# A change to a kernel

A Trainium2 kernel in raw Bass. Each change is traced through the code before it is run; then its result is given, and at the end why.

## The inputs

From the reference program:

~~~python
D_MODEL = 1024
BATCH = 1
SEQ = 512
DEPTH = 2
NORM_EPS = 1e-6
D_FF = 2816
D_MIX = D_MODEL
MLA_HEADS = 8
MLA_NOPE_DIM = 64
MLA_ROPE_DIM = 32
MLA_V_DIM = 64
MLA_QK_DIM = MLA_NOPE_DIM + MLA_ROPE_DIM
MLA_Q_RANK = 256
MLA_KV_RANK = 128
MLA_WIDTH = MLA_HEADS * MLA_V_DIM
ROPE_THETA = 10000.0
Q_BLOCK = 128
CONV_WIDTH = D_MIX // 4
CONV_KERNEL = 31
HY_WIDTH = D_MIX - MLA_WIDTH - CONV_WIDTH
HY_ORDER = 2
HY_SHORT_KERNEL = 3
HY_EMB_DIM = 33
HY_FILTER_DIM = 64
HY_FAST_DECAY_PCT = 0.3
HY_SLOW_DECAY_PCT = 1.5
HY_DECAY_TARGET = 1e-2
HY_FILTER_OUT = HY_ORDER * 2 * HY_WIDTH
IN_MLA_Q = MLA_Q_RANK
IN_MLA_KV = MLA_KV_RANK
IN_MLA_KPE = MLA_ROPE_DIM
IN_CONV = 2 * CONV_WIDTH
IN_HY = (HY_ORDER + 1) * HY_WIDTH
OFF_Q = 0
OFF_KV = OFF_Q + IN_MLA_Q
OFF_KPE = OFF_KV + IN_MLA_KV
OFF_CONV = OFF_KPE + IN_MLA_KPE
OFF_HY = OFF_CONV + IN_CONV
IN_COLS = OFF_HY + IN_HY
DEPTH_2 = 1
MEM_LEN = 256
HEAD_DIM = 64
NSA_HEADS = 16
NSA_KV_GROUPS = 4
CMP_LEN = 32
CMP_STRIDE = 16
def setup_inputs(seed=0):
    out = dict(first_inputs(seed))
    for name, value in second_inputs(seed + 1).items():
        if name != "x":
            out[name + "_2"] = value
    return out
def setup_inputs(seed=0):
    import zlib
    import numpy as np
    out = dict(_drawn_inputs(seed))
    spreads = {}
    factors = {'conv_ln_b': 2.895,
     'hy_filt_freq': 5.54,
     'g_mix_2': 3.128,
     'cmp_pos_k_2': 64.0,
     'cmp_pos_v_2': 64.0,
     'b_rg_a_2': 33.855,
     'b_rg_i_2': 8.0,
     'g_mem_2': 8.0,
     'g_mlp_2': 10.204,
     'g_final_2': 8.065,
     'conv_b_2': 3.632}
    for name, (base, spread) in spreads.items():
        noise = np.random.default_rng([zlib.crc32(name.encode()), seed]).standard_normal(out[name].shape)
        drawn = base * np.exp(spread * noise) if base else spread * noise
        out[name] = __import__('jax').numpy.asarray(drawn.astype(out[name].dtype))
    for name, factor in factors.items():
        out[name] = (out[name] * factor).astype(out[name].dtype)
    return out
~~~

## The kernel

This version passes the check below. Parts that the changes do not touch are left out, as marked.

~~~python
import itertools
import math
from contextlib import ExitStack
import numpy as np
import concourse.bass as bass
from concourse import mybir
F32 = mybir.dt.float32
F32R = mybir.dt.float32r
I32 = mybir.dt.int32
ALU = mybir.AluOpType
ACT = mybir.ActivationFunctionType
AX = mybir.AxisListType
P = 128
T = 512
# ... lines 15 to 19 left out
DEPTH = 2
# ... lines 21 to 24 left out
TAPS = 31
# ... lines 26 to 34 left out
XHEADS = 4
PARTS2 = (12, 12, 8)
BLOCKS2 = (("gm2", 8), ("k", 4), ("q", 8), ("v", 4), ("g", 1), ("c", 4), ("gm0", 8))
BESIDE = [b for p in range(8) for b in [("gm0", p)] + ([("q", p + 1)] if p < 7 else []) + [("gm2", p)]]
STEPS1 = ((8, 8, 8), (12, 8))
W_IN = (0, 2, 1, 3) + tuple(range(4, 14))
CHUNKS = [c for p in range(8) for c in ((4, 8, 8, 4) if p < 7 else (4, 8, 4, 0))]
FIRST = [sum(CHUNKS[0:s]) for s in range(len(CHUNKS) + 1)]
RING = 4
SPLIT = 2
PIECES = 4
SLOT = 12 * P
MAGIC = 1.5 * 2.0 ** 23
TWO_PI = (6.28125, 1.93500518798828125e-3, 3.0199159819567e-7)
NEG = -1e30
FLOOR = -1e29
LAYER_COLS = [("g_ffn1", 8), ("g_mix", 8), ("g_q", 2), ("g_kv", 1), ("conv_w", 2 * TAPS), ("conv_b", 2),
              ("ln_g", 2), ("ln_b", 2), ("short_w", 18), ("short_b", 6), ("fb", 3), ("freq", 1),
              ("hy_d", 4), ("g_out", 8), ("g_ffn2", 8)]
# ... lines 54 to 59 stand in the diff
        for name, n in LAYER_COLS:
            places[name, layer] = at
            at += n
    for name, n in LAST_COLS:
        places[name] = at
        at += n
    return places, at
def stream():
    first = {8: 0, 10: 0, 12: 0}
    out = []
    def add(k, n):
        out.append((k, first[k], n))
        first[k] += n
    def ffn(parts, per):
        for part in parts:
            add(8, per * part)
            add(part, 8)
    for _ in range(DEPTH):
        ffn(PARTS, 2)
# ... lines 79 to 86 left out
    for name, count in BLOCKS2:
        at[name] = first[8]
        first[8] += count
# ... lines 90 to 100 left out
    before = FIRST[s - 1] if s else 0
# ... lines 102 to 104 left out
class Walk:
    def __init__(self):
        self.n = self.m = self.aux = self.sq = self.norm = self.full = self.split = 0
        self.tables = self.hid = self.rope = self.unit = self.part = self.item = self.vec = self.act = self.loads = self.sums = self.gate = 0
# ... lines 109 to 121 left out
def build(nc, d):
# ... lines 123 to 125 left out
    with ctx:
# ... lines 127 to 129 left out
        K1 = 1024
        KB2 = T * 4
        X_AT, U_AT, RING_AT = 0, 16 * K1, 48 * K1
        H_AT = 96 * K1
# ... lines 134 to 157 left out
        mx, nb, sums, e0, ri = (place(name, [P, 8, 8], F32, at + 1536 + 256 * k)
                                for k, name in enumerate(("mx", "nb", "sums", "e0", "ri")))
        weighed, inverse = mx[:, 0, :], nb[:, 0, :]
        mxc, sumc, ric, floors = (place(name, [P, 8], F32, at + 1536 + 5 * 256 + 32 * k)
                                  for k, name in enumerate(("mxc", "sumc", "ric", "floors")))
        assert at + 1536 + 5 * 256 + 4 * 32 <= 175 * K1
        R_AT = 175 * K1
        def mid(name, shape, at, dt=F32):
            return place(name, shape, dt, at)
        hm_q = mid("hm_q", [P, 4, T], H_AT)
        a_in = mid("a_in", [P, 2, T], R_AT + 8 * K1)
        g_sig = mid("g_sig", [P, 2, T], R_AT + 12 * K1)
        y_mla = mid("y_mla", [P, 4, T], R_AT + 8 * K1)
        tails = place("tails", [P, 8, SLOT], F32, RING_AT)[:, :, KC * P:SLOT]
        hy, y_conv = tails[:, 0:6, :], tails[:, 6:8, :]
        PADW = T + TAPS - 1
        conv_pad = mid("conv_pad", [P, 2, PADW], H_AT + 8 * K1)
        f_w4 = mid("f_w4", [HYF, 1024], R_AT)
        decay = [mid(f"decay{i}", [P, T], R_AT + (4 + 10 * i) * K1) for i in range(2)]
        f_h = [mid(f"f_h{i}", [HYF, T], R_AT + (6 + 2 * i) * K1) for i in range(2)]
        f_n = mid("f_n", [P, T], R_AT + 10 * K1)
        f_a = mid("f_a", [P, T], R_AT + 12 * K1)
        f_sum = mid("f_sum", [P, 2, 2, HYC], R_AT + 8 * K1)
        f_front = mid("f_front", [P, 2, HYC], R_AT + 12 * K1)
        f_z = mid("f_z", [EMB, T], R_AT + 16 * K1)
        f_w1 = mid("f_w1", [EMB, HYF], R_AT + 18 * K1)
        f_w23 = mid("f_w23", [HYF, 2, HYF], R_AT + 18 * K1 + 256)
        fsum = mid("fsum", [P, TB, 2, HYC], R_AT + 16 * K1)
        fdif = mid("fdif", [P, TB, 2, HYC], R_AT + 24 * K1)
        dft = mid("dft", [P, 2, 2, 2, T // 2], R_AT)
        spec = mid("spec", [P, 2, 2, 2, 2, HYC], R_AT + 16 * K1)
        odds = [mid(f"odds{i}", [P, T], H_AT + 12 * K1 + 512 + 2 * i * K1) for i in range(2)]
        idft = mid("idft", [P, 2, 2, T], U_AT + 8 * K1)
        idft0 = [mid(f"idft0{j}", [P, 2, T], TMP_AT + (4 + 5 * j) * KB2) for j in range(2)]
        v_tok = mid("v_tok", [P, TB, HYC], H_AT + 24 * K1)
        v_pm = mid("v_pm", [P, 2, 2, HYC], H_AT + 28 * K1)
        y_pm = mid("y_pm", [P, 2, 2, HYC], H_AT + 32 * K1)
        prod = mid("prod", [P, 2, 2, HYC], H_AT + 16 * K1 + 512)
        y_spec = mid("y_spec", [P, 2, 2, 2, HYC], H_AT + 40 * K1)
        odds1 = [odds[0], mid("odds_last", [P, T], R_AT + 14 * K1)]
        v_tok1 = mid("v_tok1", [P, TB, HYC], U_AT + 28 * K1)
        v_pm1 = mid("v_pm1", [P, 2, 2, HYC], U_AT + 16 * K1)
        prod1 = mid("prod1", [P, 2, 2, HYC], U_AT + 20 * K1)
        y_spec1 = mid("y_spec1", [P, 2, 2, 2, HYC], U_AT + 24 * K1)
        y_pm1 = hy[:, 0:2, :].rearrange("p s (h c) -> p s h c", h=2)
        HYENA = ((odds, v_tok, v_pm, prod, y_pm, y_spec), (odds1, v_tok1, v_pm1, prod1, y_pm1, y_spec1))
        qn, kvn = hm_q[:, 0:2, :], hm_q[:, 2:3, :]
        q_all = mid("q_all", [P, HEADS, T], H_AT + 16 * K1)
        k_all = mid("k_all", [P, HEADS, T], H_AT + 32 * K1)
        v_all = mid("v_all", [P, TB, T], U_AT)
# ... lines 208 to 213 stand in the diff
        w_ra = mid("w_ra", [P, 2, KC, P], H_AT)
        xc = [mid(f"xc{i}", [P, T], H_AT + (8 + 2 * i) * K1) for i in range(2)]
        kx = mid("kx", [P, 2, MEM], H_AT + 12 * K1)
        vx = mid("vx", [P, 2, MEM], H_AT + 14 * K1)
        rs, sqt, gm1, rw, ra, rh = (mid(name, [P, T], H_AT + (16 + 2 * i) * K1)
                                    for i, name in enumerate(("rs", "sqt", "gm1", "rw", "ra", "rh")))
        lamt = mid("lamt", [P, 8, KC], H_AT + 28 * K1)
        mem_t = mid("mem_t", [P, KC, MEM], R_AT + 20 * K1)
        mem_sq = mid("mem_sq", [P, KC, MEM], H_AT + 29 * K1)
        mem_hi = mid("mem_hi", [P, KC, MEM], H_AT + 29 * K1, F32R)
        mem_lo = mid("mem_lo", [P, KC, MEM], H_AT + 37 * K1, F32R)
        qx = mid("qx", [P, 2, T], R_AT + 16 * K1)
        ox = mid("ox", [P, 2, T], R_AT + 28 * K1)
        w_xo = mid("w_xo", [P, 2, D], R_AT + 20 * K1)
        gm2 = sg[1]
        prob_x = [mid(f"prob_x{i}", [P, MEM], TMP_AT + 4 * KB2 + i * MEM * 4) for i in range(6)]
        ptx = [mid(f"ptx{i}", [P, 4, P], H_AT + (40 + 2 * i) * K1) for i in range(2)]
        q2 = mid("q2", [P, KC, T], H_AT)
# ... lines 232 to 235 left out
        c_blk = mid("c_blk", [P, 16, GROUPS, NCMP], R_AT + 20 * K1)
# ... lines 237 to 262 left out
        def sem(name):
            return ctx.enter_context(nc.semaphore(name))
# ... lines 265 to 281 left out
        dve_link = sem("dve_link")
        vec_ready = sem("vec_ready")
# ... lines 284 to 295 left out
        mem_squared = sem("mem_squared")
        mem_scaled = sem("mem_scaled")
        mem_high = sem("mem_high")
        mem_low = sem("mem_low")
        x_full = sem("x_full")
        x_max = sem("x_max")
        x_exp = sem("x_exp")
        x_norm = sem("x_norm")
        x_turned = sem("x_turned")
        x_taken = sem("x_taken")
        x_values = sem("x_values")
        x_out = sem("x_out")
        c_less = sem("c_less")
        c_exp = sem("c_exp")
        c_norm = sem("c_norm")
        c_turned = sem("c_turned")
        c_taken = sem("c_taken")
        o_taken = sem("o_taken")
        consts_in = sem("consts_in")
# ... lines 315 to 320 stand in the diff
        f_prod = sem("f_prod")
        turn_done = sem("turn_done")
        turn_taken = sem("turn_taken")
        fwd_done = sem("fwd_done")
        odd_taken = sem("odd_taken")
        even_taken = sem("even_taken")
        first_tables_in = sem("first_tables_in")
        back_done = sem("back_done")
        rope_turned = sem("rope_turned")
        rope_taken = sem("rope_taken")
        rope_put = sem("rope_put")
        f_angle = sem("f_angle")
        f_sine = sem("f_sine")
        f_folded = sem("f_folded")
        f_total = sem("f_total")
        dft_in = sem("dft_in")
        spec_full = sem("spec_full")
        spec_odd = sem("spec_odd")
        spec_taken = sem("spec_taken")
# ... lines 340 to 344 left out
        def col(name, layer, k, rows=P):
            c = places[(name, layer) if layer is not None else name] + k
            return cols[0:rows, c:c + 1]
# ... lines 348 to 401 left out
        def _(sp):
# ... lines 403 to 406 left out
            for k, first, count in plan:
# ... lines 408 to 410 left out
                    if i is not None or n + j >= RING:
                        sp.wait_ge(w_split, at_turn(n + j - RING + 1, RING, i))
                    index = first + j if i is None else i * RING + (first + j)
                    block_ = src[bass.ds(index, 1)].rearrange("o p f -> (o p) f")
                    sp.dma_start(w_raw[slot][:, 0:k * P], block_).then_inc(w_loaded[slot], 16)
                if count % RING:
                    for j in range(count):
                        load(j)
                else:
                    for j in range(RING):
                        load(j)
                    with sp.Fori(1, count // RING) as i:
                        for j in range(RING):
                            load(j, i)
                n += count
            for c in range(KC):
                sp.wait_ge(out_ready, c + 1)
                sp.dma_start(d["out"][:, c, :], out_t[:, c, :]).then_inc(out_written, 16)
# ... lines 429 to 435 stand in the diff
                    raw = w_raw[m % RING][:, 0:k * P]
                    hi = w_hi[m % SPLIT][:, 0:k * P]
                    lo = w_lo[m % SPLIT][:, 0:k * P]
                    pool.wait_ge(w_loaded[m % RING], at_turn(16 * (m // RING + 1), 16, i))
                    if i is not None:
                        pool.sem_inc(pool_tick, 1)
                    if i is not None or m >= SPLIT:
                        pool.wait_ge(gemm_done, at_turn(m - SPLIT + 1, RING, i))
                        if i is not None:
                            pool.sem_inc(pool_tick, 1)
                    pool.tensor_scalar(hi, raw, 1.0, 1.0, ALU.mult, ALU.mult).then_inc(w_hi_ready, 1)
                    pool.wait_ge(w_hi_ready, at_turn(m + 1, RING, i))
                    size = k * P // PIECES
                    for q in range(PIECES):
                        part = slice(q * size, q * size + size)
                        ins = pool.tensor_tensor(lo[:, part], raw[:, part], hi[:, part].bitcast(F32), ALU.subtract)
                    ins.then_inc(w_split, 1)
                if count % RING:
                    for j in range(count):
                        split(j)
# ... lines 456 to 461 stand in the diff
                n += count
        @block.tensor
        def _(pe):
            w = Walk()
            def open_bank(m, i=None):
                if i is not None or m >= 4:
                    pe.wait_ge(taken[m % 4], at_turn(m // 4, 1, i))
                return ring[m % 4]
            def multiply(n, out, k, rhs_hi, rhs_lo, i=None, ready=None, order=None):
                pe.wait_ge(w_split, at_turn(n + 1, RING, i))
                hi, lo = weights(n, k)
                for s, c in enumerate(order or range(k)):
                    if ready is not None:
                        ready(s)
                    pe.matmul(out, hi[:, c, :], rhs_hi(c), start=(s == 0), stop=False)
                    pe.matmul(out, hi[:, c, :], rhs_lo(c), start=False, stop=False)
                    mm = pe.matmul(out, lo[:, c, :], rhs_hi(c), start=False, stop=(s == k - 1))
                mm.then_inc(gemm_done, 1)
# ... lines 480 to 507 left out
            def looped(count, body):
                for j in range(4):
                    body(j, None)
                with pe.Fori(1, count // 4) as i:
                    for j in range(4):
                        body(j, i)
                w.n += count
                w.m += count
            def ffn(parts, per, steps=None, layer=0):
                at = 0
                for p, part in enumerate(parts):
# ... lines 519 to 522 left out
                    for count in steps[p] if steps else (per * part,):
                        looped(count, up)
# ... lines 525 to 536 left out
            def filter_products(layer, at):
# ... lines 538 to 546 left out
                elif at >= 4:
# ... lines 548 to 568 left out
            def attention(units, beside_slot):
# ... lines 570 to 572 left out
                for s in range(len(units) + VALUES):
# ... lines 574 to 593 left out
                    if s >= VALUES and (s - VALUES) % 2 == 1:
# ... lines 595 to 599 left out
                        for b in range(nb_):
                            for c in range(nc_):
                                last = b == nb_ - 1 and c == nc_ - 1
                                for u, k in both:
                                    mm = pe.matmul(product[w.item % 2][u["rows"], P * u["i"]:P * u["i"] + P],
                                                   u["v"][b][c], u["pt"][k % 4][:, b, c, :],
                                                   start=(b == 0 and c == 0), stop=last, skip_group_check=True)
                                    if last:
# ... lines 608 to 614 left out
            def pairs(units):
# ... lines 616 to 620 left out
                at, turns = 0, 0
# ... lines 622 to 626 left out
                for s in range(steps + 2):
                    now = [(units[2 * s + e], u0 + 2 * s + e) for e in range(2)] if s < steps else []
                    last = [(units[2 * s - 2 + e], u0 + 2 * s - 2 + e) for e in range(2)] if 1 <= s <= steps else []
# ... lines 630 to 642 left out
                    if now:
                        pe.wait_ge(exp_done, p0 + parts_of(units, 2 * s))
                        pe.wait_ge(rope_done, w.rope)
                        for b in range(2):
                            for e, (u, _) in enumerate(now):
# ... lines 648 to 671 left out
                    first = last and last[0][0]["i"] == 0
                    groups = last[0][0]["i"] + 1 if last else 0
                    gaps = groups + 1 + (1 if first else 0)
                    gap = iter(range(gaps))
                    project(next(gap), gaps)
                    if first:
                        pe.wait_ge(c_norm, last[0][0]["head"] // 2 + 1)
                        pe.wait_ge(g_taken, turns)
# ... lines 680 to 684 left out
                        pe.wait_ge(c_taken, last[0][0]["head"] // 2 + 1)
                    for g in range(groups):
                        pe.wait_ge(g_taken, turns)
                        for x_ in range(4 * g, 4 * g + 4):
                            part, c = divmod(x_, groups)
                            e, b = divmod(part, 2)
                            u, k = last[e]
# ... lines 692 to 695 left out
                        turns += 1
# ... lines 697 to 711 left out
                    if last:
                        if first:
                            pe.wait_ge(o_taken, w.item)
                            g = last[0][0]["head"] // (HEADS2 // GROUPS)
# ... lines 716 to 718 left out
                        pe.wait_ge(g_taken, turns)
                        for b in range(2):
                            for c in range(groups):
                                end = b == 1 and c == groups - 1
                                for e, (u, k) in enumerate(last):
# ... lines 724 to 728 left out
                        if last[1][0]["closes"]:
# ... lines 730 to 741 left out
            def mixer(layer):
# ... lines 743 to 753 left out
                v0 = w.vec
# ... lines 755 to 758 left out
                def turn(o):
# ... lines 760 to 763 left out
                    else:
                        pe.wait_ge(vec_ready, v0 + 4)
# ... lines 766 to 771 left out
                def forward(o, j):
# ... lines 773 to 775 left out
                    elif o == 1:
# ... lines 777 to 794 left out
                for at_, k in enumerate(W_IN[0:11]):
                    project_in(k)
                    if at_ == 2:
# ... lines 798 to 809 left out
                for j in range(2):
                    pe.wait_ge(vec_ready, v0 + j + 1)
# ... lines 812 to 818 left out
                for g, (a, m) in enumerate(at["rope q"]):
# ... lines 820 to 831 left out
                for t, (a, m) in enumerate(at["v"]):
# ... lines 833 to 844 left out
                for g, m in enumerate(at["turned q"]):
# ... lines 846 to 848 left out
                def sums_of_squares(out, tiles=2, first=True, last=True):
                    for c in range(tiles):
                        pe.wait_ge(sq_ready, w.sq + 1)
                        pe.matmul(out[:, :], ones[:, :], sq[w.sq % 2][:, :], start=(first and c == 0),
                                  stop=(last and c == tiles - 1), skip_group_check=True).then_inc(sq_used, 1)
                        w.sq += 1
                    if last:
                        w.norm += 1
                def beside_slot(s):
                    if s in (2, 3, 4, 5):
                        c, j = divmod(s - 2, 2)
                        if s == 2:
                            pe.wait_ge(tables_in, 16 * (layer + 1))
                        mm = back(1, c, j, banks[3 + 2 * c])
                        if j == 1:
                            mm.then_inc(back_done, 1)
                    elif s == 7:
                        pe.wait_ge(act_ready, w.act + 6)
                    elif s == 12:
# ... lines 868 to 874 stand in the diff
                    elif s == 20:
# ... lines 876 to 882 stand in the diff
                        sums_of_squares(banks[3])
                    elif s == 33:
                        sums_of_squares(banks[5], 1, first=False, last=False)
                pe.wait_ge(odd_taken, 4 * layer + 4)
                pe.wait_ge(even_taken, 4 * layer + 4)
                pe.wait_ge(vec_ready, v0 + 7)
# ... lines 889 to 895 stand in the diff
                def half(j, begin, end):
                    n = w.n + j
                    if begin == 0:
                        pe.wait_ge(w_split, n + 1)
                        halves[j] = open_bank(w.m + j)
                    hi, lo = weights(n, KC)
                    for i in range(begin, end):
                        if j == 0:
                            u_arrives(i)
                        c, out = late[i], halves[j][:, :]
                        pe.matmul(out, hi[:, c, :], u_hi[:, c, :], start=(i == 0), stop=False, skip_group_check=True)
                        pe.matmul(out, hi[:, c, :], u_lo[:, c, :], start=False, stop=False, skip_group_check=True)
                        mm = pe.matmul(out, lo[:, c, :], u_hi[:, c, :], start=False, stop=(i == KC - 1),
                                       skip_group_check=True)
                    if end == KC:
                        mm.then_inc(gemm_done, 1)
                for j in range(2):
                    half(j, 0, 2)
                sums_of_squares(banks[5], 1, first=False)
# ... lines 915 to 929 left out
            pe.wait_ge(vec_ready, 1)
            w.vec += 1
            w.loads += 2
            for layer in range(DEPTH):
                norm_x()
                ffn(PARTS, 2, STEPS1, layer)
                if layer == 0:
                    w.vec += 2
# ... lines 938 to 944 left out
            w.vec += 1
# ... lines 946 to 964 left out
            w.vec += KC
# ... lines 966 to 972 left out
            for k in range(2):
# ... lines 974 to 977 left out
                for tc in range(2):
                    for c in range(KC):
                        for q, (a_, b_) in enumerate(((mem_hi, hi), (mem_lo, hi), (mem_hi, lo))):
# ... lines 981 to 985 left out
            def cross(k):
                if k < 8:
                    hp, i = divmod(k, TB)
                    if k == 0:
                        for m in range(kx_ready - 5, kx_ready + 1):
                            wait_taken(pe, m)
                        pe.wait_ge(vec_ready, w.vec)
# ... lines 993 to 1020 left out
            for side in range(2):
# ... lines 1022 to 1033 left out
                w.vec += 1
                pe.wait_ge(vec_ready, w.vec)
# ... lines 1036 to 1104 left out
        def _(act):
# ... lines 1106 to 1118 left out
            def norm(srcs, dim, ready, highs=None, size=T, between=None, m=None):
                for c, s in enumerate(srcs):
# ... lines 1121 to 1131 left out
                take(std[:, 0:size], ring[m % 4][:, 0:size], m, ACT.Sqrt, scale=1.0 / dim, bias=col("eps", None, 0))
# ... lines 1133 to 1138 left out
            def norm_x(ready, scaled_later=False, split=True, over_operands=False):
# ... lines 1140 to 1155 left out
                take(std[:, :], ring[m % 4][:, :], m, ACT.Sqrt, scale=1.0 / D, bias=col("eps", None, 0))
# ... lines 1157 to 1159 left out
                elif not scaled_later:
# ... lines 1161 to 1166 left out
            def looped(count, per, body):
                body(None)
                with act.Fori(1, count // per) as i:
                    body(i)
            def ffn(parts, per, steps=None, layer=0):
                at = 0
                for p, part in enumerate(parts):
# ... lines 1174 to 1191 left out
                    for count in steps[p] if steps else (per * part,):
                        looped(count, 4, turn)
                        w.n += count
                        w.m += count
                        w.hid += count // per
                        first += count // per
# ... lines 1198 to 1219 left out
            def filter_sines(layer, at):
                if at == 0 and layer == 0:
# ... lines 1222 to 1224 left out
                    for k, (table, angle) in enumerate(((sinq, f_a), (cosq, f_n))):
                        act.wait_ge(vec_ready, w.vec + k + 1)
# ... lines 1227 to 1229 left out
                    w.vec += 2
                    w.act += 2
                elif 1 <= at < 4:
# ... lines 1233 to 1235 left out
                elif at == 4:
# ... lines 1237 to 1239 left out
                elif at == 5:
# ... lines 1241 to 1279 left out
            def pairs(units):
# ... lines 1281 to 1283 left out
                turns = turns_before = 0
                for s in range(steps + 2):
# ... lines 1286 to 1290 left out
                    for b in ended:
# ... lines 1292 to 1299 left out
                        elif kind == "gm2":
# ... lines 1301 to 1315 left out
                    for e in range(2):
                        for g in range((groups + 1) // 2 * e, (groups + 1) // 2 if e == 0 else groups):
                            act.wait_ge(g_turned, turns + 1)
# ... lines 1319 to 1321 left out
                            turns += 1
# ... lines 1323 to 1337 left out
                    turns_before = turns
# ... lines 1339 to 1343 left out
            def mixer(layer):
# ... lines 1345 to 1349 left out
                v0 = w.vec
                for k in W_IN[0:8]:
# ... lines 1352 to 1355 left out
                    elif k >= 4:
# ... lines 1357 to 1396 left out
                for name, dim, used in (("norm q", QRANK, 1), ("norm kv", KVRANK, 0)):
# ... lines 1398 to 1400 left out
                    take(std[:, :], ring[m % 4][:, :], m, ACT.Sqrt, scale=1.0 / dim, bias=col("eps", None, 0))
                    w.norm += 1
                w.full += 3
                for g, (a, m) in enumerate(at["rope q"]):
# ... lines 1405 to 1409 left out
                for t, (a, m) in enumerate(at["v"]):
# ... lines 1411 to 1417 left out
                def deviation(src, used, dim):
                    act.wait_ge(sq_used, used)
                    act.wait_ge(rinv_ready, w.norm)
                    act.activation(std[:, :], src, ACT.Sqrt, scale=1.0 / dim, bias=col("eps", None, 0)).then_inc(root_in, 1)
                    w.norm += 1
                def high(c, src, full_at):
                    act.wait_ge(u_full, full_at)
                    act.activation(u_hi[:, c, :], src, ACT.Copy).then_inc(u_hi_ready, 1)
                i0, sq0 = w.item, w.sq
                def squared_tile(t):
                    act.wait_ge(o_taken, i0 + t + 1)
                    square(y_mla[:, t, :])
                def beside_slot(s):
                    if s < 6:
                        h = s + 2
                        act.wait_ge(rope_put, 3 * layer + 3)
                        act.activation(q_all[NOPE:QK, h, :], htmp[h // 4][ROPE * (h % 4):ROPE * (h % 4) + ROPE, :],
                                       ACT.Copy).then_inc(act_ready, 1)
                    elif s in (8, 10):
                        act.wait_ge(vec_ready, v0 + 8 + (s - 8) // 2)
                        square(hy[:, 4 + (s - 8) // 2, :])
# ... lines 1439 to 1445 stand in the diff
                    elif s in (22, 23):
                        act.wait_ge(back_done, 2 * (layer + 1))
                        high(s - 16, hy[:, s - 18, :], w.full + s - 21)
# ... lines 1449 to 1455 stand in the diff
                        for t in range(2):
                            act.wait_ge(act_ready, w.act + 7 + t)
                            square(y_conv[:, t, :])
                    elif s == 31:
                        squared_tile(2)
                    elif s == 32:
                        deviation(banks[3][:, :], sq0 + 8, CONVC)
                attention(mla_units(), beside_slot)
                squared_tile(3)
                for t in range(2):
# ... lines 1466 to 1472 stand in the diff
                    to_high(u_hi[:, c, :])
                w.n += 8
                w.m += 8
            act.dma_start(rot[:, :], d["rot1"]).then_inc(small_in, 16)
            act.dma_start(cosq[0:QK, :].bitcast(I32), d["positions"]).then_inc(small_in, 16)
            w.loads += 2
            load_filter(0)
            act.wait_ge(consts_in, 16 * 3)
            w.vec += 1
            for layer in range(DEPTH):
                if layer:
                    load_filter(layer)
                norm_x((lambda c: None) if layer == 0 else x_updated, scaled_later=True)
                ffn(PARTS, 2, STEPS1, layer)
                mixer(layer)
                norm_x(x_updated, scaled_later=True, over_operands=True)
                ffn(PARTS, 2)
            norm_x(x_updated, split=False)
# ... lines 1491 to 1499 left out
            w.vec += 1
            v0 = w.vec
            for t in range(KC):
# ... lines 1503 to 1505 left out
                if t >= 2:
                    act.wait_ge(vec_ready, v0 + t - 1)
# ... lines 1508 to 1510 left out
                if t >= 1:
                    act.wait_ge(vec_ready, v0 + t)
                take(gm1[:, :], ring[m % 4][:, :], m, ACT.Sigmoid)
                for k, (dst, b) in enumerate(((rs, "b_a"), (isg, "b_i"))):
                    a, m = w.small()
                    small_done(a)
                    take(dst[:, :], ring[m % 4][:, :], m, ACT.Sigmoid, bias=col(b, None, t))
# ... lines 1518 to 1531 left out
                elif t == 3:
                    act.wait_ge(mem_in, 16)
                    act.activation(mem_sq[:, :, :], mem_t[:, :, :], ACT.Square).then_inc(mem_squared, 1)
                elif t == 4:
                    a, m = w.small()
                    small_done(a)
                    take(std[:, 0:MEM], ring[m % 4][:, 0:MEM], m, ACT.Sqrt, scale=1.0 / D, bias=col("eps", None, 0))
                elif t == 6:
                    act.wait_ge(mem_scaled, 1)
                    act.activation(mem_hi[:, :, :], mem_t[:, :, :], ACT.Copy).then_inc(mem_high, 1)
            w.vec += KC
            act.wait_ge(vec_ready, w.vec)
# ... lines 1544 to 1574 left out
            for side in range(2):
                if side == 1:
                    act.wait_ge(vec_ready, w.vec)
# ... lines 1578 to 1587 left out
                w.vec += 1
# ... lines 1589 to 1656 left out
        def _(dve):
# ... lines 1658 to 1669 left out
            def arrived(ins):
                w.vec += 1
                return ins.then_inc(vec_ready, 1)
            def norm(srcs, gains, outs=None, lows=None, highs=None, size=T, signal=None, gathered=False, m=None,
# ... lines 1674 to 1688 left out
                count = len(srcs)
                for c in range(count + 1):
                    if c < count:
# ... lines 1692 to 1703 left out
                w.full += count
                if outs is None:
                    w.split += count
            def x_tiles():
                return [x[:, c, :] for c in range(KC)]
            def norm_x(name, layer, gathered=True):
                norm(x_tiles(), lambda c: col(name, layer, c), lows=[u_lo[:, c, :] for c in range(KC)],
# ... lines 1711 to 1763 left out
            def looped(turns, body):
                body(None)
                with dve.Fori(1, turns) as i:
# ... lines 1767 to 1779 left out
            def ffn(parts, per, gains=None, steps=None, layer=0):
                at = 0
                for p, part in enumerate(parts):
# ... lines 1783 to 1815 left out
                    for count in steps[p] if steps else (per * part,):
                        looped(count // 4, turn)
                        w.n += count
                        w.m += count
                        w.hid += count // per
                        first += count // per
                        if per == 2:
                            w.gate += count // per
# ... lines 1824 to 1843 left out
            def filter_angles(layer, at):
                if at == 0 and layer == 0:
# ... lines 1846 to 1848 left out
                    link(dve.tensor_scalar(ang, ang, col("invf", None, 0, QK), None, ALU.mult))
                    reduce_angle(ang, n_)
                    arrived(clamp_angle(ang))
                    dve.wait_ge(vec_ready, w.vec)
# ... lines 1853 to 1855 left out
                elif 1 <= at < 4:
# ... lines 1857 to 1860 left out
                    elif layer == 0:
                        dve.wait_ge(act_ready, w.act)
                    dve.wait_ge(f_prod, 7 * layer + l + 1)
                    link(dve.tensor_scalar(arg, banks[4 + l % 2][0:HYF, :], col("fb", layer, l, HYF),
                                           col("freq", layer, 0, HYF), ALU.add, ALU.mult))
                    reduce_angle(arg, n_)
                    clamp_angle(arg).then_inc(f_angle, 1)
                elif at >= 4:
                    for t in (2 * (at - 4), 2 * (at - 4) + 1):
# ... lines 1870 to 1877 left out
                        for b, half in enumerate((f_front[:, :, :], rear)):
# ... lines 1879 to 1892 left out
            def rotate(raw, outs, cos, sin, rows, cols_, m_raw, temps=sq, mark=None):
# ... lines 1894 to 1905 left out
                for k, (out, r0) in enumerate(outs):
# ... lines 1907 to 1942 left out
            def pairs(units, take_tile):
# ... lines 1944 to 1949 left out
                for s in range(steps + 2):
# ... lines 1951 to 2011 left out
                    for e in range(2 if s < steps else 0):
                        u, k = units[2 * s + e], u0 + 2 * s + e
                        j, n = k % 8, u["n"]
                        dve.wait_ge(exp_done, p0 + parts_of(units, 2 * s + e + 1))
                        link(dve.scalar_tensor_tensor(sums[:, j, 1:2], e0[:, j, 0:1], col("npad", None, u["i"]),
                                                      sums[:, j, 1:2], ALU.mult, ALU.add))
                        link(dve.reciprocal(ri[:, j, 0:2], sums[:, j, 0:2]))
                        for b in range(2):
                            keep = u["keep"][k % 4][b][:, 0:n]
                            dve.tensor_scalar(keep, keep, ri[:, j, b:b + 1], u["gate"][:, b:b + 1], ALU.mult,
                                              ALU.mult).then_inc(p_norm, 1)
                w.unit += len(units)
                w.part += parts_of(units, len(units))
            def mixer(layer):
                def c(name, k, rows=P):
                    return col(name, layer, k, rows)
                a_sum, m_sum = w.small()
                norm_x("g_mix", layer)
                small_done(a_sum)
                link(dve.tensor_tensor(weighed[:, 0:4], ring[m_sum % 4][:, 0:4],
                                       cols[:, places["hy_d", layer]:places["hy_d", layer] + 4], ALU.mult))
# ... lines 2033 to 2042 stand in the diff
                        dve.wait_ge(dve_link, last[t])
                        if tap == 0:
                            ins = dve.tensor_scalar(acc, src, c("conv_w", TAPS * t), c("conv_b", t), ALU.mult, ALU.add)
                        else:
                            ins = dve.scalar_tensor_tensor(acc, src, c("conv_w", TAPS * t + tap), acc,
                                                           ALU.mult, ALU.add)
                        if tap < TAPS - 1:
                            last[t] = step(ins)
                        else:
                            arrived(ins)
                def take_spectrum(part):
                    dve.wait_ge(spec_full, 8 * layer + 4 * part + 4)
                    for j in range(2):
                        dve.wait_ge(spec_odd, 4 * layer + 2 * part + j + 1)
                        even, odd = (v.rearrange("p (o c) -> p o c", o=2) for v in (banks[5 + 2 * j][:, :], odds[j][:, :]))
                        step(dve.tensor_tensor(spec[:, part, :, j, 0, :], even, odd, ALU.add))
                        dve.tensor_tensor(spec[:, part, :, j, 1, :], even, odd, ALU.subtract).then_inc(spec_taken, 1)
                def shorten(k):
# ... lines 2061 to 2069 left out
                def through(o, j):
# ... lines 2071 to 2075 left out
                    dve.wait_ge(vec_ready, w.vec)
# ... lines 2077 to 2088 left out
                def gated(o, ch):
                    dve.wait_ge(vec_ready, w.vec)
# ... lines 2091 to 2124 left out
                def padded(t):
                    wait_taken(dve, at["in", 2 + t][1])
                    wait_taken(dve, at["in", t][1])
                    last[t] = step(dve.tensor_tensor(conv_pad[:, t, TAPS // 2:TAPS // 2 + T], a_in[:, t, :],
                                                     g_sig[:, t, :], ALU.mult))
                for t in range(2):
# ... lines 2131 to 2133 left out
                    if t == 0:
                        take_spectrum(0)
                        step(dve.memset(conv_pad[:, :, 0:TAPS // 2], 0.0))
                        step(dve.memset(conv_pad[:, :, PADW - TAPS // 2:PADW], 0.0))
                        padded(0)
                        convolve(4)
                    else:
                        convolve(10)
                padded(1)
                take_spectrum(1)
                convolve(22)
                for k in range(8, 11):
                    shorten(k)
                    convolve(3)
# ... lines 2148 to 2167 left out
                dve.wait_ge(rope_put, 3 * layer + 2)
                for h in range(2):
                    ins = dve.tensor_copy(q_all[NOPE:QK, h, :], htmp[0][ROPE * h:ROPE * h + ROPE, :])
                arrived(ins)
                def scaled(tile, gain):
                    return dve.scalar_tensor_tensor(tile, tile, gain, rinv[:, :], ALU.mult, ALU.mult)
                def inverted(i, quarter):
                    part = slice(P * quarter, P * quarter + P)
                    if quarter == 0:
                        dve.wait_ge(root_in, 4 * layer + i)
                        dve.wait_ge(u_full, w.full)
                        dve.wait_ge(vec_ready, w.vec)
                    ins = dve.reciprocal(rinv[:, part], std[:, part])
                    if quarter == 3:
                        ins.then_inc(rinv_ready, 1)
                        w.norm += 1
                def low(c, src):
                    dve.wait_ge(u_hi_ready, w.split + 1)
                    dve.tensor_tensor(u_lo[:, c, :], src, u_hi[:, c, :].bitcast(F32),
# ... lines 2187 to 2198 stand in the diff
                        dve.wait_ge(mean_done, layer + 1)
                        for t in range(2):
                            arrived(dve.scalar_tensor_tensor(y_conv[:, t, :], banks[5][:, :], -1.0 / CONVC,
                                                             y_conv[:, t, :], ALU.mult, ALU.add))
                    elif s in (19, 20):
                        dve.wait_ge(rinv_ready, w.norm)
                        scaled(hy[:, s - 15, :], c("g_out", s - 13)).then_inc(u_full, 1)
                        w.full += 1
                    elif s in (22, 23, 24, 25):
                        inverted(2, s - 22)
                    elif s in (26, 27):
                        dve.wait_ge(rinv_ready, w.norm)
                        arrived(scaled(y_conv[:, s - 26, :], c("ln_g", s - 26)))
                    elif s in (28, 29):
                        low(s - 22, hy[:, s - 24, :])
                    elif s in (33, 34, 35, 36):
                        inverted(3, s - 33)
                attention(mla_units(), lambda tile, src: dve.tensor_copy(y_mla[:, tile, :], src), beside_slot)
                assert next(taps, None) is None
# ... lines 2218 to 2221 left out
                for t in range(2):
                    scaled(y_conv[:, t, :], c("g_out", 4 + t)).then_inc(u_full, 1)
                w.full += 2
                for t in range(2):
                    low(4 + t, y_conv[:, t, :])
# ... lines 2227 to 2229 left out
                pass_over_x(1.0, lambda k: col("g_ffn2", layer, k), over_operands=True)
# ... lines 2231 to 2233 left out
            pass_over_x(None, lambda k: col("g_ffn1", 0, k))
            for layer in range(DEPTH):
                ffn(PARTS, 2, None, STEPS1, layer)
                mixer(layer)
                ffn(PARTS, 2, (lambda k: col("g_ffn1", layer + 1, k)) if layer < DEPTH - 1 else None)
            norm(x_tiles(), lambda c: col("g_final1", None, c), outs=x_tiles(), gathered=True)
# ... lines 2240 to 2257 left out
            w.vec += 1
            dve.sem_inc(vec_ready, 1)
            n0, m0, v0 = w.n, w.m, w.vec
            def mark(t):
                return m0 + 5 * t + (1 if t > 4 else 0)
            def causal_conv(t):
                m = mark(t)
                dve.wait_ge(gemm_done, n0 + 3 * t + 1)
                src, acc = ring[m % 4], xc[t % 2]
                link(dve.tensor_scalar(acc[:, :], src[:, :], col("conv_w2", None, 4 * t + 3),
                                       col("conv_b2", None, t), ALU.mult, ALU.add))
                for k in (2, 1):
                    link(dve.scalar_tensor_tensor(acc[:, 3 - k:T], src[:, 0:T - 3 + k], col("conv_w2", None, 4 * t + k),
                                                  acc[:, 3 - k:T], ALU.mult, ALU.add))
                dve.scalar_tensor_tensor(acc[:, 3:T], src[:, 0:T - 3], col("conv_w2", None, 4 * t),
                                         acc[:, 3:T], ALU.mult, ALU.add).then_inc(taken[m % 4], 1)
            causal_conv(0)
            for t in range(KC):
# ... lines 2276 to 2297 left out
                if t in (4, 5):
                    for c in range(4 * (t - 4), 4 * (t - 4) + 4):
                        ins = dve.scalar_tensor_tensor(mem_t[:, c, :], mem_t[:, c, :], col("g_mem", None, c),
# ... lines 2301 to 2338 left out
            def shifted(side, half):
                for i in range(8 * half, 8 * half + 8):
                    ins = dve.tensor_scalar(c_blk[:, i, :, :], c_dup[:, :, 2 * i:2 * i + 16 * (NCMP - 1) + 1:16],
                                            col(("pos_k", "pos_v")[side], None, i), None, ALU.add)
# ... lines 2343 to 2388 left out
            pass_over_x(1.0, lambda k: col("g_mlp", None, k), over_operands=True)
            ffn(PARTS2, 1)
            norm(x_tiles(), lambda c: col("g_final2", None, c), outs=[out_t[:, c, :] for c in range(KC)],
# ... lines 2392 to 2450 left out
def layout(a):
# ... lines 2452 to 2462 left out
    for i in range(DEPTH):
# ... lines 2464 to 2493 left out
    for i in range(DEPTH):
        conv = a["conv_dw_w"][i].reshape(TAPS, 2, P).transpose(2, 1, 0).reshape(P, 2 * TAPS)
# ... lines 2496 to 2520 left out
    k["w_qb"] = a["mla_w_qb"].reshape(DEPTH, 2, P, HEADS * QK).transpose(0, 2, 1, 3)
    k["w_kvb"] = a["mla_w_kvb"].reshape(DEPTH, P, HEADS, 2, VDIM).transpose(0, 1, 3, 2, 4).reshape(DEPTH, P, 2, T)
    ra = np.zeros((P, 2, KC, P), f)
    for j, name in enumerate(("w_rg_a_2", "w_rg_i_2")):
# ... lines 2525 to 2546 left out
~~~

## The check

Each version is built for the chip and then run in the instruction-level simulator with its race detector on. The run must end, and the outputs must be finite and agree with the reference within bounds. A version can fail by a data race, a semaphore race, a deadlock, NaN or inf, wrong values, a read of memory that it has not written, or a refusal by the build. The simulator fills memory that was never written with NaN and refuses most reads of bytes that still belong to an earlier tile.

## Change 1, to the kernel above

~~~diff
--- before.py
+++ after.py
@@ -54,6 +54,9 @@
 LAST_COLS = [("g_final1", 8), ("g_mix2", 8), ("conv_w2", 32), ("conv_b2", 8), ("b_a", 8), ("b_i", 8),
              ("lam", 8), ("g_mem", 8), ("g_mlp", 8), ("g_final2", 8), ("pos_k", 16), ("pos_v", 16),
              ("eps", 1), ("npad", 4), ("padfloor", 4), ("invf", 1)]
+POOL_AT = 23
+TURNS = [(t, tap) for t in range(2) for tap in range(14)] + [(t, tap) for tap in range(14, POOL_AT) for t in (1, 0)] \
+    + [(0, tap) for tap in range(POOL_AT, TAPS)]
 def column_places():
     at, places = 0, {}
     for layer in range(DEPTH):
@@ -208,6 +211,7 @@
         w_qn = mid("w_qn", [P, 2, HEADS * NOPE], R_AT + 8 * K1)
         w_qr = mid("w_qr", [P, 2, HEADS * ROPE], R_AT + 12 * K1)
         w_kvb = mid("w_kvb", [P, 2, T], TMP_AT + 7 * KB2)
+        weighted = mid("weighted", [P, T], R_AT + 30 * K1)
         pt = [mid(f"pt{i}", [P, 1, TB, P], R_AT + 2 * i * K1) for i in range(4)]
         y2 = mid("y2", [P, KC, T], R_AT)
         gm0 = mid("gm0", [P, 2, T], R_AT + 16 * K1)
@@ -315,6 +319,7 @@
         small_in = sem("small_in")
         tables_in = sem("tables_in")
         mean_done = sem("mean_done")
+        pool_tap = sem("pool_tap")
         root_in = sem("root_in")
         f_in = sem("f_in")
         decay_in = [sem(f"decay_in{i}") for i in range(2)]
@@ -429,7 +434,17 @@
             sp.wait_ge(out_written, 16 * KC)
         @block.gpsimd
         def _(pool):
-            n = 0
+            def taps(layer):
+                pool.wait_ge(vec_ready, 3 + 14 * layer + 7)
+                acc = y_conv[:, 1, :]
+                for i, tap in enumerate(range(POOL_AT, TAPS)):
+                    at_ = 2 * (layer * (TAPS - POOL_AT) + i)
+                    pool.wait_ge(pool_tap, at_)
+                    pool.tensor_scalar(weighted[:, :], conv_pad[:, 1, tap:tap + T], col("conv_w", layer, TAPS + tap), None,
+                                       ALU.mult).then_inc(pool_tap, 1)
+                    pool.wait_ge(pool_tap, at_ + 1)
+                    pool.tensor_tensor(acc, acc, weighted[:, :], ALU.add).then_inc(pool_tap, 1)
+            n = layer = 0
             for k, first, count in plan:
                 def split(j, i=None):
                     m = n + j
@@ -456,6 +471,9 @@
                 else:
                     for j in range(RING):
                         split(j)
+                        if (k, count) == (8, 8) and layer < DEPTH and j == 1:
+                            taps(layer)
+                            layer += 1
                     with pool.Fori(1, count // RING) as i:
                         for j in range(RING):
                             split(j, i)
@@ -868,7 +886,8 @@
                         pe.wait_ge(vec_ready, v0 + 8)
                         sums_of_squares(banks[3])
                     elif s == 15:
-                        pe.wait_ge(vec_ready, v0 + 11)
+                        pe.wait_ge(vec_ready, v0 + 10)
+                        pe.wait_ge(pool_tap, 2 * (TAPS - POOL_AT) * (layer + 1))
                         for t in range(2):
                             mm = pe.matmul(banks[5][:, :], ones[:, :], y_conv[:, t, :], start=(t == 0), stop=(t == 1))
                         mm.then_inc(mean_done, 1)
@@ -876,7 +895,7 @@
                         pe.wait_ge(root_in, 4 * layer + 1)
                         sums_of_squares(banks[3])
                     elif s == 26:
-                        pe.wait_ge(vec_ready, v0 + 13)
+                        pe.wait_ge(vec_ready, v0 + 12)
                         sums_of_squares(banks[5], last=False)
                     elif s == 31:
                         pe.wait_ge(root_in, 4 * layer + 2)
@@ -889,7 +908,7 @@
                 attention(mla_units(), beside_slot)
                 w.full += 8
                 w.act += 8
-                w.vec += 15
+                w.vec += 14
                 w.split += 8
                 late = (6, 7, 4, 5, 0, 1, 2, 3)
                 halves = {}
@@ -1439,7 +1458,7 @@
                     elif s == 13:
                         deviation(banks[3][:, :], sq0 + 2, HYC)
                     elif s in (17, 18):
-                        act.wait_ge(vec_ready, v0 + 12 + s - 17)
+                        act.wait_ge(vec_ready, v0 + 11 + s - 17)
                         square(y_conv[:, s - 17, :])
                     elif s == 21:
                         deviation(banks[3][:, :], sq0 + 4, CONVC)
@@ -1449,7 +1468,7 @@
                     elif s in (24, 25):
                         squared_tile(s - 24)
                     elif s in (27, 28):
-                        act.wait_ge(vec_ready, v0 + 14 + s - 27)
+                        act.wait_ge(vec_ready, v0 + 13 + s - 27)
                         act.activation(y_conv[:, s - 27, :], y_conv[:, s - 27, :], ACT.Silu,
                                        bias=col("ln_b", layer, s - 27)).then_inc(act_ready, 1)
                     elif s == 29:
@@ -1466,7 +1485,7 @@
                     high(4 + t, y_conv[:, t, :], w.full + 3 + t)
                 deviation(banks[5][:, :], w.sq, 512)
                 w.full += 4
-                w.vec += 15
+                w.vec += 14
                 w.act += 8
                 w.split += 4
                 for c in range(4):
@@ -2033,10 +2052,7 @@
                 dve.reciprocal(inverse[:, 0:4], ring[m_sum % 4][:, 0:4]).then_inc(taken[m_sum % 4], 1)
                 at = mixer_banks(w)
                 v0 = w.vec
-                turns = [(0, tap) for tap in range(14)]
-                turns += [(1, tap) for tap in range(14)]
-                turns += [(t, tap) for tap in range(14, TAPS) for t in range(2)]
-                taps, last = iter(turns), [0, 0]
+                taps, last = iter(TURNS), [0, 0]
                 def convolve(count):
                     for t, tap in itertools.islice(taps, count):
                         src, acc = conv_pad[:, t, tap:tap + T], y_conv[:, t, :]
@@ -2187,12 +2203,10 @@
                                       ALU.subtract).then_inc(u_ready, 1)
                     w.split += 1
                 def beside_slot(s):
-                    if s < 5:
-                        convolve(2)
+                    if s < 5 or s in (7, 9, 10, 11):
+                        convolve(1)
                     elif s in (6, 8):
                         gated(1, (s - 6) // 2)
-                    elif s in (5, 7, 9, 10, 11, 12, 13):
-                        convolve(1)
                     elif s in (14, 15, 17, 18):
                         inverted(1, (14, 15, 17, 18).index(s))
                     elif s == 16:
~~~

### Trace

1. The hunks, in order.
 - `POOL_AT = 23` and a module-level `TURNS`: the convolution's order of (tile, tap).
 - `weighted`: [P, 512] fp32, 2 KiB at R_AT + 30K.
 - Semaphore `pool_tap`.
 - `taps(layer)` on the Pool queue: reads `conv_pad[:, 1]`, `cols`, `y_conv[:, 1]`; writes `weighted`, `y_conv[:, 1]`.
 - Its call after `split(1)` of a plan entry (8, 8), for `layer < DEPTH`.
 - PE: s==15 waits v0+10 and `pool_tap`; s==26 waits v0+12; `w.vec += 14`.
 - ACT: waits v0+11.. and v0+13..; `w.vec += 14`.
 - DVE: `iter(TURNS)`, and fewer `convolve` calls beside attention.

2. `TURNS` count. 2·14 = 28, then taps 14..22 on both tiles = 18, then tile 0 taps 23..30 = 8, so 54. Calls before attention: 4 + 10 + 22 + 3·3 = 45. The old beside calls were 5·2 + 7 = 17, and 45 + 17 = 62, the old total, so the omitted lines hold none. The new beside calls are s = 0..4 (5) and 7, 9, 10, 11 (4), so 9, and 45 + 9 = 54. The assertion on an exhausted iterator holds.

3. Order within the turns. The first 14 are tile 0, before `padded(1)`. The next 22 start with tile 1 tap 0, whose `last[1]` is the step value of `padded(1)`. Turn 45 is 28 + 17: eight pairs cover taps 14..21, then (1, 22). Tile 1's last DVE tap is therefore issued before attention. Turns 46..54 are (0, 22)..(0, 30), the last at s=11. Each still waits `dve_link` on `last[t]`, so the accumulator's read-after-write is held. Only tile 0 reaches `arrived`.

4. `vec_ready` arithmetic. Old total 15: gated twice, convolution twice, mean twice, gain twice, so seven up to the q_all copies. New: v0+7 copies, v0+8 and v0+9 gated at s=6 and 8, v0+10 tile 0's tap 30 at s=11, v0+11 and v0+12 centring at s=16, v0+13 and v0+14 gain at s=26, 27. ACT's squares wait 11 and 12, its Silu waits 13 and 14, PE s==26 waits 12, totals 14. DVE counts through `arrived`. All agree.

5. Does bank 5 stay safe at s==15? `banks[5]` held back(1, c=1), read by gated(1, 1) at s=8 as v0+9. The v0+10 increment comes later, at s=11, so the wait covers that read. The mean matmul does not overwrite unread data.

6. Pool's constant `3 + 14 * layer + 7`. PE begins with `w.vec += 1`, adds 2 in layer 0's FFN, so v0 = 3. After mixer 0 it is 17, with no later addition printed before mixer 1. The waits are 10 and 24, v0+7 both times. The producer is `arrived(ins)` on the q_all copies, after (1, 22) on DVE. The passing code lets one increment cover earlier DVE instructions, as in `take_spectrum` with `spec_taken`; the Trainium skill on TensorE states that ACT and DVE are strict FIFO, so an engine-attached update on the later copy follows the tap's write.

7. Pool's own chain. Layer 0, i=0: waits 0, multiply makes 1, waits 1, add makes 2. Middle, i=4: waits 8, then 9, leaves 10. Last, i=7: waits 14, then 15, leaves 16. Layer 1 starts at 2·8 = 16 and ends at 32. PE waits 2·8·(layer+1) = 16, 32. Both the read of `weighted` and its overwrite by the next multiply are waited for.

8. Where does the call fire? `ffn` adds (8, per·part) and (part, 8); `STEPS1` sums to 24 and 20, hence parts 12 and 10 and entries (8, 24), (12, 8), (8, 20), (10, 8): none is (8, 8). The mixer's additions are in omitted lines; `w.n += 8` for the output projection fits an entry (8, 8). The first two such entries would be the two layers'.

9. Can Pool waiting there starve anybody? `split(0)` and `split(1)` have run, which is what `half(0)` and `half(1)` wait for. `split(2)` needs gemm_done ≥ n+1, and that increment comes from `half(0)`, after attention. Pool was already idle there, and nothing before attention could depend on split(2). `split(1)` needs only the n earlier products, done before. The wait for v0+7 also precedes attention. PE at s==15 waits for Pool, which waits on nothing PE does later. No cycle.

10. Bytes of `weighted`: R+30K..32K. `spec` is [P,2,2,2,2,256] = 16 KiB at R+16K..32K, so `weighted` lies on part 1, o 1, j 1. Is that still read during attention? Its reader is the order-1 product on DVE; PE's `back(1, ...)` in slots 2..5 consumes products, and no DVE slot calls `through`, so the product is issued before v0+7. `fdif` (R+24K..32K) feeds the spectrum, earlier still. `pt` is R+0..8K, `y_mla` R+8..16K, `w_qn` and `w_qr` end at R+14K. `ox` and `c_blk` belong to the second block. The next writes of `fdif` and `spec` follow the mixer, hence PE's wait on `pool_tap`. Locations in omitted lines cannot be checked.

11. `conv_pad` is 2·542·4 = 4336 bytes at H+8K, ending H+12K+240; `odds` starts at H+12K+512, `q_all` at H+16K. Pool's last slice is 30..541, inside 542. `padded(1)` and both memsets precede v0+7. Later overwrites follow the PE wait.

12. `y_conv[:, 1]` is slot 7's tail, columns 1024..1535; Pool's k=8 splits use columns below 1024. DVE next writes it at s==16 after `mean_done`, which follows `pool_tap`. ACT squares it after that.

13. Legality and values. All Pool operands are SBUF fp32 from partition 0, with a [P,1] scalar; the form `col(...), None, ALU.mult` is already used on DVE. Weight column `TAPS + tap` is tile 1's, taps 23..30 once each, and the bias came with tap 0. `cols` is already used by DVE before it raises v0+7.

14. Weighing: the counts, the chain and the queue position agree. The riskiest access is Pool's first write of `weighted` over `spec`, closed by `pool.wait_ge(vec_ready, 3 + 14 * layer + 7)`. What stays open is the omitted address map and plan entries. The forecast is a pass.

Verdict before the run: it passes the check (chance of passing: 82 in 100).

### Result

The version passed the check. It also gave the right result on a Trainium2 chip.

## Why change 1 passed

A near version failed with a data race:

~~~text
RaceCondition: Single-core race (core 0)
READ(tails_92) without proper synchronization with prior op WRITE(tails_92) which is Pool instruction #387, but this READ is only synchronized with Pool instructions through #375.
Prior Instruction I-1802 :  PL TensorTensor wait:S[pool_tap]>=1 out=[dt.float32@tails_92_set+11776:[[12288, 128], [1, 512]]] in=[dt.float32@tails_92_set+11776:[[12288, 128], [1, 512]], dt.float32@weighted_131_set:[[512, 128], [1, 512]]] op=AluOpType.add  update:S[pool_tap]++1
[cut]
~~~

From that version to this one:

~~~diff
--- before.py
+++ after.py
@@ -56,5 +56,5 @@
              ("eps", 1), ("npad", 4), ("padfloor", 4), ("invf", 1)]
 POOL_AT = 23
-TURNS = [(t, tap) for t in range(2) for tap in range(14)] + [(t, tap) for tap in range(14, POOL_AT) for t in range(2)] \
+TURNS = [(t, tap) for t in range(2) for tap in range(14)] + [(t, tap) for tap in range(14, POOL_AT) for t in (1, 0)] \
     + [(0, tap) for tap in range(POOL_AT, TAPS)]
 def column_places():
~~~

The weak point is `y_conv[:, 1, :]`, an accumulator that DVE hands to Pool in mid-sum. Pool starts after `pool.wait_ge(vec_ready, 3 + 14 * layer + 7)`, which the `arrived(ins)` on the `q_all` copies meets. That wait orders only DVE work issued before those copies.

The printed `convolve` calls issue 4 + 10 + 22 + 9 = 45 turns by then: 28, plus 17 of the interleaved ones. With `for t in (1, 0)`, turn 45 is (1, 22), tile 1's last DVE tap; everything later is tile 0. With the near version's `for t in range(2)`, turn 45 is (0, 22), and (1, 22) becomes turn 46, issued at s == 0, after the increment that releases Pool.

The message fits. The Pool `TensorTensor` waits `S[pool_tap]>=1`, so it is layer 0's first add, and it writes `tails_92` at +11776 = 7·1536 + 1024, which is `y_conv[:, 1, :]`. The unnamed READ is likely DVE's (1, 22), whose `dve_link` wait orders it only against DVE.

The deciding rule comes from code and message: a semaphore wait covers no instruction queued behind its increment. The TensorE page adds that VectorE's queue is strict FIFO. The passing version ran correctly on the chip; no chip run of the near version is shown.

The trace in hindsight. Step 3 decided it: turn 45 is (1, 22), so "Tile 1's last DVE tap is therefore issued before attention", and step 6 tied Pool's wait to the copies behind it. Recounted, 45 + 9 = 54 turns, 14 increments per layer, waits 10 and 24, and `pool_tap` 16 and 32 all hold.

Step 14 put the greatest risk at `weighted` over `spec`; the near run locates the sensitive access at the `y_conv[:, 1, :]` handover, closed in steps 3 and 6.

Steps 8, 10 and 12 rested partly on left-out lines: the mixer's plan entries, the last reader of `spec`, and the slot addresses. The pass reports no conflict at any of them.

To carry over. When the tail of an accumulation moves to another engine behind an existing semaphore count, count the interleaved turns issued before that increment and check that the first engine's last access to the shared accumulator is among them; swapping two tiles within a pair can decide it.
